# A change to a kernel

A Trainium2 kernel in Tile for eight cores. Each change is traced through the code before it is run; then its result is given, and at the end why.

## The inputs

From the reference program:

~~~python
D_MODEL = 2048
BATCH = 1
SEQ = 256
DEPTH = 1
CHUNK = 64
MIX_WIDTH = D_MODEL
RET_HEADS = 4
RET_DIM = MIX_WIDTH // 2 // RET_HEADS
RET_WIDTH = RET_HEADS * RET_DIM
ATT_Q_HEADS = 16
ATT_KV_HEADS = 2
ATT_GROUP = ATT_Q_HEADS // ATT_KV_HEADS
ATT_DIM = (MIX_WIDTH - RET_WIDTH) // ATT_Q_HEADS
ATT_WIDTH = ATT_Q_HEADS * ATT_DIM
ATT_KV_WIDTH = ATT_KV_HEADS * ATT_DIM
WINDOW = 128
WINDOW_CHUNKS = WINDOW // CHUNK
D_FF = 5632
CONV_WIDTH = 3
RET_ROT_BASE = 10000.0
EPS = 1e-6
IN_WIDTH = 4 * RET_WIDTH + ATT_WIDTH + 2 * ATT_KV_WIDTH
N_MOD = 6
kernel_name = "hybrid_retention_swa_convglu_adaln"
_drawn_inputs = setup_float32
def setup_float32(seed: int = 0) -> dict:
    key = jax.random.key(0)
    ks = jax.random.split(key, 20)
    f32 = jnp.float32
    n = lambda k, shape, s: jax.random.normal(k, shape, f32) * s
    return {
        "x": n(ks[0], (BATCH, SEQ, D_MODEL), 1.0),
        "c": n(ks[1], (BATCH, D_MODEL), 1.0),
        "w_ada": n(ks[2], (DEPTH, D_MODEL, N_MOD * D_MODEL), 0.5 * D_MODEL ** -0.5),
        "b_ada": n(ks[3], (DEPTH, N_MOD * D_MODEL), 0.02),
        "g_mix": 1.0 + n(ks[4], (DEPTH, D_MODEL), 0.05),
        "w_in": n(ks[5], (DEPTH, D_MODEL, IN_WIDTH), D_MODEL ** -0.5),
        "b_in": n(ks[6], (DEPTH, IN_WIDTH), 0.02),
        "sinks": n(ks[7], (DEPTH, ATT_Q_HEADS), 1.0),
        "w_out": n(ks[8], (DEPTH, MIX_WIDTH, D_MODEL), MIX_WIDTH ** -0.5),
        "g_ffn": 1.0 + n(ks[9], (DEPTH, D_MODEL), 0.05),
        "w_up": n(ks[10], (DEPTH, D_MODEL, 2 * D_FF), D_MODEL ** -0.5),
        "w_conv": n(ks[11], (DEPTH, CONV_WIDTH, D_FF), CONV_WIDTH ** -0.5),
        "b_conv": n(ks[12], (DEPTH, D_FF), 0.02),
        "w_down": n(ks[13], (DEPTH, D_FF, D_MODEL), D_FF ** -0.5),
        "w_final_ada": n(ks[14], (D_MODEL, 2 * D_MODEL), 0.5 * D_MODEL ** -0.5),
        "b_final_ada": n(ks[15], (2 * D_MODEL,), 0.02),
        "g_final": 1.0 + n(ks[16], (D_MODEL,), 0.05),
    }
def setup_float32(seed=0):
    import zlib
    import numpy as np
    out = dict(_drawn_inputs(seed))
    spreads = {}
    factors = {'g_mix': 4.289, 'b_in': 6.597, 'sinks': 8.0, 'g_ffn': 3.695, 'b_conv': 8.0}
    for name, (base, spread) in spreads.items():
        noise = np.random.default_rng([zlib.crc32(name.encode()), seed]).standard_normal(out[name].shape)
        drawn = base * np.exp(spread * noise) if base else spread * noise
        out[name] = __import__('jax').numpy.asarray(drawn.astype(out[name].dtype))
    for name, factor in factors.items():
        out[name] = (out[name] * factor).astype(out[name].dtype)
    return out
def setup_inputs():
    return {k: jnp.asarray(v).astype(jnp.bfloat16) for k, v in setup_float32(0).items()}
~~~

## The kernel

This version passes the check below. Parts that the changes do not touch are left out, as marked.

~~~python
import numpy as np
import ml_dtypes
import concourse.bass as bass
import concourse.tile as tile
from concourse import mybir
F32 = mybir.dt.float32
BF = mybir.dt.bfloat16
AF = mybir.ActivationFunctionType
ALU = mybir.AluOpType
AX = mybir.AxisListType
EIGHT = ("core_a", "core_b", "hbm")
EPS = 1e-6
def input_shard_spec():
    return {
        "x": (None, None, EIGHT),
        "g_mix": (None, EIGHT),
        "g_ffn": (None, EIGHT),
        "g_final": (EIGHT,),
        "w_out": (None, None, EIGHT),
        "w_conv": (None, None, EIGHT),
        "b_conv": (None, EIGHT),
        "w_down": (None, EIGHT, None),
    }
def _tables():
# ... lines 25 to 30 left out
    D = np.zeros((8, 128, 3, 128), np.float32)
# ... lines 32 to 50 left out
def kernel(tc, ins, outs):
    nc = tc.nc
    G = [list(range(8))]
    out = outs[0]
    T = _tables()
# ... lines 56 to 58 left out
    dt_idb = nc.inline_tensor(T["idb"], name="t_idb")
# ... lines 60 to 62 left out
    j = pid // 2
    with tc.sbuf_pool(name="sb", bufs=1) as sb, tc.sbuf_pool(name="wk", bufs=2) as wk, tc.sbuf_pool(
        name="adw", bufs=24
    ) as adw, tc.psum_pool(name="ps", bufs=1) as ps:
        def bank(shape, name, dt, tag, bufs):
            t = ps.tile([128, 512 * (4 // mybir.dt.size(dt))], dt, name=name, tag=tag, bufs=bufs)
            n = int(np.prod(shape[1:]))
            v = t[0 : shape[0], 0:n]
            return v if len(shape) == 2 else v.rearrange("p (a b) -> p a b", a=shape[1])
        def acc(shape, name, dt=F32):
            return bank(shape, name, dt, "acc", 6)
        def ms(shape, name, dt=F32):
            return bank(shape, name, dt, "ms", 2)
        cT = sb.tile([128, 16], BF, name="cT")
        nc.sync.dma_start(out=cT[:], in_=ins["c"][0, :].rearrange("(p k) -> p k", p=128))
        xo = sb.tile([128, 2, 256], BF, name="xo")
        nc.sync.dma_start(out=xo[:], in_=ins["x"][0].rearrange("(h p) c -> p h c", p=128))
        idb = sb.tile([128, 128], BF, name="idb")
        nc.scalar.dma_start(out=idb[:], in_=dt_idb[:, :])
        vrow = sb.tile([65, 2560], BF, name="vrow")
        voff = {}
        cur = {0: 0, 32: 0, 64: 0}
        def vload(name, src, n, a=None, pr=0):
            o = cur[pr]
            voff[name] = (pr, o)
            dst = vrow[pr : pr + 1, o : o + n]
            if a is not None:
                dst = dst.rearrange("o (a b) -> o a b", a=a)
            nc.gpsimd.dma_start(out=dst, in_=src)
            cur[pr] += n
        own = 256 * pid
        vload("b_ada", ins["b_ada"][0:1, :].rearrange("o (a b) -> o a b", a=6)[:, :, bass.ds(own, 256)], 1536, 6)
        vload("g_mix", ins["g_mix"][0:1, :], 256)
        off = [256 * j + 1024 * p2, 4096 + 256 * j - 2048 * p2, 5120 - p2 * (2048 - 256 * j)]
        for s in range(3):
            vload(f"b_in{s}", ins["b_in"][0:1, bass.ds(off[s], 256)], 256)
        vload("g_ffn", ins["g_ffn"][0:1, :], 256, pr=64)
        vload("w_conv", ins["w_conv"][0:1].rearrange("o k f -> o (k f)"), 2112, pr=32)
        vload("b_conv", ins["b_conv"][0:1, :], 704, pr=64)
        vload("g_fin", ins["g_final"][:].rearrange("(o f) -> o f", o=1), 256, pr=64)
        vload(
            "b_fin",
            ins["b_final_ada"][:].rearrange("(o a b) -> o a b", o=1, a=2)[:, :, bass.ds(own, 256)],
            512,
            2,
            64,
        )
        sinkr = sb.tile([1, 4], BF, name="sinkr")
        nc.gpsimd.dma_start(out=sinkr[:], in_=ins["sinks"][0:1, bass.ds(4 * j, 4)])
        wada = ins["w_ada"][0].rearrange("(p k) n -> p k n", p=128)
        wfin = ins["w_final_ada"].rearrange("(p k) n -> p k n", p=128)
        def ada_load(m):
            tiles = []
            for q in range(4):
                t = adw.tile([128, 4, 256], BF, name=f"ada{m}_{q}", tag="w2k")
                if m < 6:
                    src = wada[:, 4 * q : 4 * q + 4, bass.ds(m * 2048 + own, 256)]
                else:
                    src = wfin[:, 4 * q : 4 * q + 4, bass.ds((m - 6) * 2048 + own, 256)]
                nc.sync.dma_start(out=t[:], in_=src)
                tiles.append(t)
            return tiles
        adaw = {}
        adaw[1] = ada_load(1)
        adaw[0] = ada_load(0)
        idf = sb.tile([128, 128], F32, name="idf")
        nc.scalar.dma_start(out=idf[:], in_=dt_idf[:, :])
        rot = sb.tile([128, 2, 256], F32, name="rot")
        Dt = sb.tile([128, 3, 128], F32, name="Dt")
        sel = sb.tile([128, 128], BF, name="sel")
        win = {}
        def win_load(s):
            for q in range(4):
                t = adw.tile([128, 4, 256], BF, name=f"win{s}_{q}", tag="w2k")
                src = ins["w_in"][0].rearrange("(k p) n -> p k n", p=128)[:, 4 * q : 4 * q + 4, bass.ds(off[s], 256)]
                nc.sync.dma_start(out=t[:], in_=src)
                win[s, q] = t
        win_load(0)
        nc.sync.dma_start(out=rot[:], in_=dt_rot[:, :, :])
        win_load(1)
        nc.sync.dma_start(out=Dt[:], in_=dt_D[bass.ds(pid, 1)].rearrange("o p b t -> p (o b) t"))
        nc.sync.dma_start(out=sel[:], in_=dt_sel[bass.ds(pid, 1)].rearrange("o p t -> p (o t)"))
        win_load(2)
        wout = []
        for q in range(4):
            t = adw.tile([128, 4, 256], BF, name=f"wout{q}", tag="w2k")
            nc.sync.dma_start(out=t[:], in_=ins["w_out"][0].rearrange("(k p) n -> p k n", p=128)[:, 4 * q : 4 * q + 4, :])
            wout.append(t)
        adaw[2] = ada_load(2)
        adaw[4] = ada_load(4)
        adaw[3] = ada_load(3)
        GW = [384, 320]
        G0 = [0, 384]
        wup = {}
        wtail = sb.tile([128, 16, 128], BF, name="wtail")
        wupv = ins["w_up"][0].rearrange("(k p) n -> p k n", p=128)
        for g in range(2):
            for q in range(8):
                t = sb.tile([128, 2, 2, GW[g]], BF, name=f"wup{g}_{q}")
                for ab in range(2):
                    nc.sync.dma_start(
                        out=t[:, :, ab, :],
                        in_=wupv[:, 2 * q : 2 * q + 2, bass.ds(5632 * ab + G0[g] + 704 * pid, GW[g])],
                    )
                wup[g, q] = t
                if g == 1:
                    nc.gpsimd.tensor_copy(
                        out=wtail[:, 2 * q : 2 * q + 2, :].rearrange("p k (a f) -> p k a f", a=2), in_=t[:, :, :, 256:320]
                    )
        KT = [128] * 5 + [64]
        wdn = {}
        for k in range(6):
            for hh in range(2):
                t = adw.tile([128, 4, 256], BF, name=f"wdn{k}_{hh}", tag="w2k")
                v = t[0 : KT[k]].rearrange("p a b -> p (a b)")
                nc.sync.dma_start(out=v, in_=ins["w_down"][0, 128 * k : 128 * k + KT[k], 1024 * hh : 1024 * hh + 1024])
                wdn[k, hh] = v
        adaw[5] = ada_load(5)
        adaw[7] = ada_load(7)
        adaw[6] = ada_load(6)
        onesf = sb.tile([128, 128], F32, name="onesf")
        nc.vector.memset(onesf[:], 1.0)
        halff = sb.tile([128, 128], F32, name="halff")
        nc.vector.memset(halff[:], 0.5)
        negh = sb.tile([128, 1], F32, name="negh")
        nc.vector.memset(negh[:], -0.5)
        oneb = sb.tile([128, 1], BF, name="oneb")
        nc.vector.memset(oneb[:], 1.0)
        cth = sb.tile([128, 16], F32, name="cth")
        nc.scalar.activation(cth[:], cT[:], AF.Tanh, scale=0.5)
        cact2 = sb.tile([128, 16], F32, name="cact2")
        nc.vector.scalar_tensor_tensor(out=cact2[:], in0=cth[:], scalar=1.0, in1=cT[:], op0=ALU.add, op1=ALU.mult)
        cact = sb.tile([128, 16], BF, name="cact")
        nc.vector.tensor_scalar(out=cact[:], in0=cact2[:], scalar1=0.5, scalar2=None, op0=ALU.mult)
        sq1 = wk.tile([128, 256], BF, name="sq1", tag="sq1")
        ss1 = sb.tile([128, 2], F32, name="ss1")
        for h in range(2):
            nc.scalar.activation(sq1[:], xo[:, h, :], AF.Square, accum_out=ss1[:, h : h + 1])
        xT = sb.tile([128, 2, 256], BF, name="xT")
# ... lines 202 to 206 left out
        vcol = sb.tile([128, 64], F32, name="vcol")
# ... lines 208 to 210 left out
        pcol = {pr: acc([128, 20], f"pcol{pr}") for pr in base}
        def col(src, n=128):
            pr, src_ap = src
            c = ccur[pr]
            lc = c - base[pr]
            nc.tensor.matmul(pcol[pr][0:n, lc : lc + 1], src_ap, oneb[pr : pr + 1, 0:1], start=True, stop=True)
            ccur[pr] += 1
            return c
        def vsl(name, o, n=128):
            pr, v = voff[name]
            return pr, vrow[pr : pr + 1, v + o : v + o + n]
        def colcopy(pr, c0, c1):
            nc.vector.tensor_copy(out=vcol[:, c0:c1], in_=pcol[pr][:, c0 - base[pr] : c1 - base[pr]])
        C = {}
# ... lines 225 to 247 left out
        for pr, c in ((32, C["w_conv", 0, 0]), (32, C["w_conv", 1, 0]), (32, C["w_conv", 2, 0]), (64, C["b_conv", 0])):
# ... lines 249 to 252 left out
        onesrow = sb.tile([1, 128], BF, name="onesrow")
        nc.vector.memset(onesrow[:], 1.0)
        nc.tensor.matmul(psk[:], onesrow[:], sinkr[:], start=True, stop=True)
        sinkc = sb.tile([128, 4], F32, name="sinkc")
        nsink = sb.tile([128, 4], F32, name="nsink")
        nc.vector.tensor_copy(out=sinkc[:], in_=psk[:])
        nc.vector.tensor_scalar(out=nsink[:], in0=psk[:], scalar1=-1.0, scalar2=None, op0=ALU.mult)
        mod = sb.tile([128, 16], F32, name="mod")
        def ada(m):
            pm = ms([128, 2], f"pm{m}")
            for ct in range(2):
                for k in range(16):
                    nc.tensor.matmul(
                        pm[:, ct : ct + 1],
                        adaw[m][k // 4][:, k % 4, 128 * ct : 128 * ct + 128],
# ... lines 268 to 270 left out
                    )
            c0 = C["b_ada", m, 0]
            nc.vector.tensor_tensor(out=mod[:, 2 * m : 2 * m + 2], in0=pm[:], in1=vcol[:, c0 : c0 + 2], op=ALU.add)
        def gscale(m, gname):
            t = sb.tile([128, 2], F32, name=f"gs{m}")
            c0 = C[gname, 0]
            nc.vector.scalar_tensor_tensor(
                out=t[:], in0=mod[:, 2 * m : 2 * m + 2], scalar=1.0, in1=vcol[:, c0 : c0 + 2], op0=ALU.add, op1=ALU.mult
            )
            return t
        W = 132
        def allgather(src, shape, name, dt=BF, rep="R p c f -> S p R c f"):
            if len(shape) == 4 or shape[2] > 8:
                n = int(np.prod(shape[1:]))
                dst = sb.tile([128, 8 * 2 * W], BF, name=name, tag="ag", bufs=6)[:, 0:n]
                if len(shape) == 4:
                    dst = dst.rearrange("p (r c f) -> p r c f", r=8, c=2)
                else:
                    dst = dst.rearrange("p (r c) -> p r c", r=8)
            else:
                dst = sb.tile(shape, dt, name=name)
            with tc.collective(replica_groups=G, shared_outs=[dst[:]], sems=1) as cc:
                (r,) = cc.sems
                inc = cc.remote_dma_broadcast_einops(dst[:], src, remote_sem=r, repeat=rep)
                cc.wait_inc(r, inc, acquire=[dst[:]])
            return dst
        def msggather(msg, name):
            dst = sb.tile([128, 8 * 2 * W], BF, name=name, tag="ag", bufs=6)
            d32 = dst[:].bitcast(F32).rearrange("p (r c) -> p r c", r=8)
            with tc.collective(replica_groups=G, shared_outs=[d32], sems=1) as cc:
                (r,) = cc.sems
                inc = cc.remote_dma_broadcast_einops(
                    d32, msg[:].rearrange("p c f -> p (c f)").bitcast(F32), remote_sem=r, repeat="R p c -> S p R c"
                )
                cc.wait_inc(r, inc, acquire=[d32])
            return dst[:].rearrange("p (r c f) -> p r c f", r=8, c=2)
        def rstd_bcast(ssum, name, lhs, scale, dst=None):
            v = wk.tile([128, 1], F32, name=f"rv_{name}", tag="rv")
            nc.vector.tensor_scalar(out=v[:], in0=ssum, scalar1=scale, scalar2=EPS, op0=ALU.mult, op1=ALU.add)
            r = sb.tile([128, 1], F32, name=f"rr_{name}")
            nc.gpsimd.tensor_tensor(out=r[:], in0=v[:], in1=negh[:], op=ALU.pow)
            if lhs is None:
                return r
            d = wk.tile([128, 128], F32, name=f"rd_{name}", tag="rd")
            nc.vector.tensor_scalar(out=d[:], in0=idf[:], scalar1=r[:], scalar2=None, op0=ALU.mult)
            pb = ms([128, 128], f"pb_{name}")
            nc.tensor.matmul(pb[:], lhs[:], d[:], start=True, stop=True)
            if dst is None:
                dst = wk.tile([128, 128], F32, name=f"rb_{name}", tag="rb")
            nc.scalar.copy(out=dst[:], in_=pb[:])
            return dst
        ada(1)
        gs1 = gscale(1, "g_mix")
        ada(0)
        m1 = []
        for h in range(2):
            t = sb.tile([128, 2, W], BF, name=f"msg1_{h}")
            nc.vector.memset(t[:, :, 128:W], 0.0)
            for ct in range(2):
                nc.vector.tensor_scalar(
                    out=t[:, ct, 0:128], in0=xT[:, ct, 128 * h : 128 * h + 128], scalar1=gs1[:, ct : ct + 1], scalar2=None, op0=ALU.mult
                )
            if h == 0:
                nc.vector.tensor_copy(out=t[:, :, 128], in_=mod[:, 0:2])
            nc.vector.tensor_copy(out=t[:, 0, 130:132].bitcast(F32), in_=ss1[:, h : h + 1])
            m1.append(msggather(t, f"m1all{h}"))
        def sumsq(mall, name):
            s = wk.tile([128, 1], F32, name=f"sm_{name}", tag="sm")
            nc.vector.tensor_reduce(out=s[:], in_=mall[:, :, 0, 130:132].bitcast(F32).rearrange("p r o -> p (r o)"), axis=AX.X, op=ALU.add)
            return s
        rb1 = []
        for h in range(2):
            t = sb.tile([128, 128], F32, name=f"rb1_{h}")
            rstd_bcast(sumsq(m1[h], f"1{h}")[:], f"1{h}", onesf, 1.0 / 2048, dst=t)
            rb1.append(t)
        bias1 = sb.tile([128, 6], F32, name="bias1")
        def proj(s, h):
            p = acc([128, 2, W], f"pj{s}{h}")
            N = 129 if h == 0 else 128
            for o in range(2):
                for k in range(16):
                    w = win[s, k // 4]
                    if s == 0:
                        l = w[:, k % 4, :].rearrange("p (c two) -> p two c", two=2)[:, o, :]
                    else:
                        l = w[:, k % 4, 128 * o : 128 * o + 128]
                    nc.tensor.matmul(p[:, o, 0:N], l, m1[h][:, k // 2, k % 2, 0:N], start=k == 0, stop=k == 15)
            if h == 0:
                c0 = C["b_in", s, 0]
                nc.vector.tensor_tensor(out=bias1[:, 2 * s : 2 * s + 2], in0=p[:, :, 128], in1=vcol[:, c0 : c0 + 2], op=ALU.add)
            return p
        def rb_b(rb, n):
            return rb[:].unsqueeze(1).to_broadcast([128, n, 128])
        rq = sb.tile([128, 2, 256], BF, name="rq")
        def seg0(h):
            p = proj(0, h)
            t = wk.tile([128, 2, 128], F32, name=f"s0t{h}", tag="s0t")
            nc.vector.tensor_tensor(out=t[:], in0=p[:, :, 0:128], in1=rb_b(rb1[h], 2), op=ALU.mult)
            tok = slice(128 * h, 128 * h + 128)
            u = wk.tile([128, 4, 128], F32, name=f"s0u{h}", tag="s0u")
            for i, (a, b) in enumerate([(0, 0), (1, 1), (0, 1), (1, 0)]):
                nc.vector.scalar_tensor_tensor(
                    out=u[:, i, :], in0=t[:, a, :], scalar=bias1[:, a : a + 1], in1=rot[:, b, tok], op0=ALU.add, op1=ALU.mult
                )
            nc.vector.tensor_tensor(out=rq[:, 0, tok], in0=u[:, 0, :], in1=u[:, 1, :], op=ALU.subtract)
            nc.gpsimd.tensor_tensor(out=rq[:, 1, tok], in0=u[:, 2, :], in1=u[:, 3, :], op=ALU.add)
            return allgather(rq[:, :, tok], [128, 8, 2, 128], f"qall{h}")
        qall = [seg0(0), seg0(1)]
        s1t = sb.tile([128, 2, 256], BF, name="s1t")
        s2t = sb.tile([128, 2, 320], BF, name="s2t")
        nc.vector.memset(s2t[:, :, 0:64], 0.0)
        def seg12(s, h):
            p = proj(s, h)
            t = wk.tile([128, 2, 128], F32, name=f"s{s}t{h}", tag="s0t")
            nc.vector.tensor_tensor(out=t[:], in0=p[:, :, 0:128], in1=rb_b(rb1[h], 2), op=ALU.mult)
            for ct in range(2):
                dst = s1t[:, ct, 128 * h : 128 * h + 128] if s == 1 else s2t[:, ct, 64 + 128 * h : 192 + 128 * h]
                nc.scalar.activation(dst, t[:, ct, :], AF.Identity, bias=bias1[:, 2 * s + ct : 2 * s + ct + 1])
        seg12(1, 0)
        seg12(1, 1)
# ... lines 391 to 396 left out
        vn = sb.tile([128, 2, 256], BF, name="vn")
        kd = sb.tile([128, 320], BF, name="kd")
        mixs = []
        qsel = sb.tile([128, 2, 256], BF, name="qsel")
        kr = rq
        def mixer(h):
            tok = slice(128 * h, 128 * h + 128)
            both = sb.tile([128, 2, 2, 128], BF, name=f"both{h}")
# ... lines 405 to 412 left out
            vw = wk.tile([128, 2, 64], BF, name=f"vw{h}", tag="vw")
            nc.vector.tensor_copy(out=vw[:], in_=pv[:])
            S = [acc([128, 2, 128], f"S{h}{hb}") for hb in range(2)]
# ... lines 416 to 426 left out
            mx = wk.tile([128, 2, 2], F32, name=f"mx{h}", tag="mx")
# ... lines 428 to 432 left out
            ngm = wk.tile([128, 4], F32, name=f"ngm{h}", tag="ngm")
            nc.vector.scalar_tensor_tensor(out=ngm[:], in0=mxf, scalar=-0.125, in1=nsink[:], op0=ALU.mult, op1=ALU.min)
            P = wk.tile([128, 4, 128], BF, name=f"P{h}", tag="P")
            den = wk.tile([128, 4], F32, name=f"den{h}", tag="den")
# ... lines 437 to 440 left out
            es = wk.tile([128, 4], F32, name=f"es{h}", tag="es")
# ... lines 442 to 444 left out
            rden = wk.tile([128, 4], F32, name=f"rden{h}", tag="rden")
# ... lines 446 to 450 left out
            PT = wk.tile([128, 4, 128], BF, name=f"PT{h}", tag="PT")
# ... lines 452 to 478 left out
            ST = wk.tile([128, 2, 128], BF, name=f"ST{h}", tag="ST")
            b0 = blocks[0][1]
            nc.vector.tensor_tensor(out=ST[:, 0:nb, :], in0=pst[:], in1=Dt[:, b0 : b0 + nb, :], op=ALU.mult)
            pro = acc([128, 2, 128], f"pro{h}")
            for ct in range(2):
                for i, (sblk, _) in enumerate(blocks):
                    nc.tensor.matmul(
                        pro[:, ct, :], vn[:, sblk, 128 * ct : 128 * ct + 128], ST[:, i, :], start=i == 0, stop=i == nb - 1
                    )
            sq = wk.tile([128, 2, 128], BF, name=f"rsq{h}", tag="rsq")
            nc.scalar.activation(sq[:], pro[:], AF.Square)
            pss = ms([128, 1], f"pss{h}")
            for ct in range(2):
                nc.tensor.matmul(pss[:], sq[:, ct, :], oneb[:], start=ct == 0, stop=ct == 1)
            rb = rstd_bcast(pss[:], f"ro{h}", halff, 1.0 / 256)
            g = s2t[:, :, 64 + 128 * h : 192 + 128 * h]
            tg = wk.tile([128, 2, 128], BF, name=f"tg{h}", tag="tg")
            nc.scalar.activation(tg[:], g, AF.Tanh, scale=0.5)
            gg = wk.tile([128, 2, 128], F32, name=f"gg{h}", tag="gg")
            nc.vector.scalar_tensor_tensor(out=gg[:], in0=tg[:], scalar=1.0, in1=g, op0=ALU.add, op1=ALU.mult)
            nc.vector.tensor_tensor(out=gg[:], in0=gg[:], in1=rb_b(rb, 2), op=ALU.mult)
            nc.vector.tensor_tensor(out=both[:, 1], in0=pro[:], in1=gg[:], op=ALU.mult)
            mine = sb.tile([128, 2, 128], BF, name=f"mixm{h}")
            nc.vector.tensor_copy(out=mine[:], in_=both[:, bass.ds(p2, 1)].rearrange("p o c t -> p (o c) t"))
            return allgather(mine[:], [128, 8, 2, 128], f"mixall{h}")
        x2 = sb.tile([128, 2, 256], F32, name="x2")
        m2 = [None, None]
        def outproj(h, mixall):
            tok = slice(128 * h, 128 * h + 128)
            p = acc([128, 2, 128], f"pw{h}")
            order = [(R, ct) for R in range(8) for ct in range(2)]
            for o in range(2):
                for i, (R, ct) in enumerate(order):
                    k = (R // 2) * 2 + ct + (0 if R % 2 else 8)
                    nc.tensor.matmul(
                        p[:, o, :], wout[k // 4][:, k % 4, 128 * o : 128 * o + 128], mixall[:, R, ct, :], start=i == 0, stop=i == 15
                    )
            msg = sb.tile([128, 2, W], BF, name=f"msg2_{h}")
            nc.vector.memset(msg[:, :, 128:W], 0.0)
            sq = wk.tile([128, 2, 128], BF, name=f"sq2{h}", tag="rsq")
            for ct in range(2):
                nc.vector.scalar_tensor_tensor(
                    out=x2[:, ct, tok], in0=p[:, ct, :], scalar=mod[:, 4 + ct : 5 + ct], in1=xT[:, ct, tok], op0=ALU.mult, op1=ALU.add
                )
                nc.vector.tensor_scalar(out=msg[:, ct, 0:128], in0=x2[:, ct, tok], scalar1=gs2[:, ct : ct + 1], scalar2=None, op0=ALU.mult)
            nc.scalar.activation(sq[:], x2[:, :, tok], AF.Square)
            pss = ms([128, 1], f"pss2{h}")
            for ct in range(2):
                nc.tensor.matmul(pss[:], sq[:, ct, :], oneb[:], start=ct == 0, stop=ct == 1)
            if h == 0:
                nc.vector.tensor_copy(out=msg[:, :, 128], in_=mod[:, 6:8])
            nc.vector.tensor_copy(out=msg[:, 0, 130:132].bitcast(F32), in_=pss[:])
            m2[h] = msggather(msg, f"m2all{h}")
        mixA = mixer(0)
        mixB = mixer(1)
        outproj(0, mixA)
        outproj(1, mixB)
        abuf = sb.tile([128, 6, 258], BF, name="abuf")
        glu = sb.tile([128, 6, 256], BF, name="glu")
        biasu = sb.tile([128, 12], F32, name="biasu")
        cst = sb.tile([128, 6], F32, name="cst")
        wsum = sb.tile([128, 6], F32, name="wsum")
        cw = [C["w_conv", k, 0] for k in range(3)]
        nc.vector.tensor_tensor(out=wsum[:], in0=vcol[:, cw[0] : cw[0] + 6], in1=vcol[:, cw[1] : cw[1] + 6], op=ALU.add)
        nc.vector.tensor_tensor(out=wsum[:], in0=wsum[:], in1=vcol[:, cw[2] : cw[2] + 6], op=ALU.add)
        rb2 = []
        def wupg(h, g):
            N = 129 if h == 0 else 128
            tok = slice(128 * h, 128 * h + 128)
            pa = acc([128, 3, W], f"pa{h}{g}")
            nb = 3 if g == 0 else 2
            pb = acc([128, 3, W], f"pbb{h}{g}")
            for i in range(3):
                for k in range(16):
                    w = wup[g, k // 2]
                    l = w[:, k % 2, 0, 128 * i : 128 * i + 128] if (g == 0 or i < 2) else wtail[:, k, :]
                    nc.tensor.matmul(pa[:, i, 0:N], l, m2[h][:, k // 2, k % 2, 0:N], start=k == 0, stop=k == 15)
                if i < nb:
                    for k in range(16):
                        w = wup[g, k // 2]
                        nc.tensor.matmul(
                            pb[:, i, 0:N], w[:, k % 2, 1, 128 * i : 128 * i + 128], m2[h][:, k // 2, k % 2, 0:N], start=k == 0, stop=k == 15
                        )
            f0 = 3 * g
            if h == 0:
                nc.vector.tensor_copy(out=biasu[:, f0 : f0 + nb], in_=pa[:, 0:nb, 128])
                nc.vector.tensor_copy(out=biasu[:, 6 + f0 : 6 + f0 + nb], in_=pb[:, 0:nb, 128])
                if g == 1:
                    nc.vector.tensor_copy(out=biasu[0:64, 5:6], in_=pa[0:64, 2, 128:129])
                    nc.vector.tensor_copy(out=biasu[0:64, 11:12], in_=pa[64:128, 2, 128:129])
                for (pr, fs) in ([(128, slice(f0, f0 + 3))] if g == 0 else [(128, slice(3, 5)), (64, slice(5, 6))]):
                    cb = C["b_conv", 0]
                    nc.vector.tensor_tensor(out=cst[0:pr, fs], in0=biasu[0:pr, fs], in1=wsum[0:pr, fs], op=ALU.mult)
                    nc.vector.tensor_tensor(
                        out=cst[0:pr, fs], in0=cst[0:pr, fs], in1=vcol[0:pr, cb + fs.start : cb + fs.stop], op=ALU.add
                    )
                    for z in range(2):
# ... lines 576 to 579 left out
            bb = wk.tile([128, 3, 128], F32, name=f"bb{h}{g}", tag="bb")
# ... lines 581 to 586 left out
            cv = wk.tile([128, 3, 128], F32, name=f"cv{h}{g}", tag="cv")
            th = wk.tile([128, 3, 128], BF, name=f"th{h}{g}", tag="th")
            for i in range(3):
# ... lines 590 to 599 left out
                for k in (1, 0):
                    nc.vector.scalar_tensor_tensor(
# ... lines 602 to 605 left out
                        op0=ALU.mult,
                        op1=ALU.add,
                    )
                nc.scalar.activation(th[0:pr, i, :], cv[0:pr, i, :], AF.Tanh, scale=0.5)
                nc.vector.scalar_tensor_tensor(
                    out=cv[0:pr, i, :], in0=bb[0:pr, i, :], scalar=biasu[0:pr, 6 + f : 7 + f], in1=cv[0:pr, i, :], op0=ALU.add, op1=ALU.mult
                )
                nc.vector.scalar_tensor_tensor(
                    out=glu[0:pr, f, tok], in0=th[0:pr, i, :], scalar=1.0, in1=cv[0:pr, i, :], op0=ALU.add, op1=ALU.mult
                )
        def wdown(h):
            tok = slice(128 * h, 128 * h + 128)
            part = sb.tile([128, 8 * 2 * W], BF, name=f"part{h}", tag="ag", bufs=6)[:, 0:2048].rearrange(
                "p (o t) -> p o t", o=16
            )
            for qd in range(4):
                p = acc([128, 4, 128], f"pd{h}{qd}")
                for i in range(4):
                    o = 4 * qd + i
                    for k in range(6):
                        nc.tensor.matmul(
                            p[:, i, :], wdn[k, o // 8][:, 128 * (o % 8) : 128 * (o % 8) + 128], glu[0 : KT[k], k, tok], start=k == 0, stop=k == 5
                        )
                if qd % 2 == 0:
                    nc.vector.tensor_copy(out=part[:, 4 * qd : 4 * qd + 4, :], in_=p[:])
                else:
                    nc.scalar.copy(out=part[:, 4 * qd : 4 * qd + 4, :], in_=p[:])
            red = sb.tile([128, 2, 128], BF, name=f"red{h}")
            with tc.collective(replica_groups=G, shared_outs=[red[:]], shared_ins=[part[:]], sems=1) as cc:
                (r,) = cc.sems
                inc = cc.remote_dma_broadcast_einops(
                    red[:], part[:], remote_sem=r, reduce="R p (S c) t -> S p c t", op=ALU.add
                )
                cc.wait_inc(r, inc, acquire=[red[:]], acquire_for_writing=[part[:]])
            return red
        hg = sb.tile([128, 2], F32, name="hg")
        fsb = sb.tile([128, 256], F32, name="fsb")
        def final(h, red, gs3):
            tok = slice(128 * h, 128 * h + 128)
            x3 = wk.tile([128, 2, 128], F32, name=f"x3{h}", tag="x3")
            x3s = wk.tile([128, 2, 128], BF, name=f"x3s{h}", tag="x3s")
            sq = wk.tile([128, 2, 128], BF, name=f"sq3{h}", tag="rsq")
            for ct in range(2):
                nc.vector.scalar_tensor_tensor(
                    out=x3[:, ct, :], in0=red[:, ct, :], scalar=hg[:, ct : ct + 1], in1=x2[:, ct, tok], op0=ALU.mult, op1=ALU.add
                )
            nc.scalar.activation(sq[:], x3[:], AF.Square)
            pss = ms([128, 1], f"pss3{h}")
            for ct in range(2):
                nc.tensor.matmul(pss[:], sq[:, ct, :], oneb[:], start=ct == 0, stop=ct == 1)
            ss = wk.tile([128, 1], F32, name=f"ss3{h}", tag="ss3")
            nc.vector.tensor_copy(out=ss[:], in_=pss[:])
            ssall = allgather(ss[:], [128, 8, 1], f"ssall{h}", F32, "R p c -> S p R c")
            pt = ms([128, 256], f"pt3{h}", BF)
            for ct in range(2):
                nc.vector.tensor_scalar(out=x3s[:, ct, :], in0=x3[:, ct, :], scalar1=gs3[:, ct : ct + 1], scalar2=None, op0=ALU.mult)
                nc.tensor.transpose(pt[:, 128 * ct : 128 * ct + 128], x3s[:, ct, :], idb[:])
            sm = wk.tile([128, 1], F32, name=f"sm3{h}", tag="sm")
            nc.vector.tensor_reduce(out=sm[:], in_=ssall[:].rearrange("p r o -> p (r o)"), axis=AX.X, op=ALU.add)
            r = rstd_bcast(sm[:], f"3{h}", None, 1.0 / 2048)
            y = sb.tile([128, 256], BF, name=f"y{h}")
            nc.vector.scalar_tensor_tensor(out=y[:], in0=pt[:], scalar=r[:], in1=fsb[:], op0=ALU.mult, op1=ALU.add)
            yall = allgather(y[:], [128, 8, 256], f"yall{h}", BF, "R p c -> S p R c")
            with tc.If(pid == 0):
                nc.sync.dma_start(out=out[0, tok, :], in_=yall[:].rearrange("p r c -> p (r c)"))
        for h in range(2):
            t = sb.tile([128, 128], F32, name=f"rb2_{h}")
            rstd_bcast(sumsq(m2[h], f"2{h}")[:], f"2{h}", onesf, 1.0 / 2048, dst=t)
            rb2.append(t)
            wupg(h, 0)
            wupg(h, 1)
        ada(5)
        ada(7)
        ada(6)
        nc.vector.tensor_scalar(out=hg[:], in0=mod[:, 10:12], scalar1=0.5, scalar2=None, op0=ALU.mult)
        gs3 = gscale(7, "g_fin")
        pf = ms([128, 256], "pf")
        for ct in range(2):
            d = wk.tile([128, 128], F32, name=f"fd{ct}", tag="rd")
            nc.vector.tensor_scalar(out=d[:], in0=idf[:], scalar1=mod[:, 12 + ct : 13 + ct], scalar2=None, op0=ALU.mult)
            nc.tensor.matmul(pf[:, 128 * ct : 128 * ct + 128], onesf[:], d[:], start=True, stop=True)
        nc.vector.tensor_copy(out=fsb[:], in_=pf[:])
        redA = wdown(0)
        redB = wdown(1)
        final(0, redA, gs3)
        final(1, redB, gs3)
~~~

## The check

Each version is built for the chip and then run in the instruction-level simulator with its race detector on. The run must end, and the outputs must be finite and agree with the reference within bounds. A version can fail by a data race, a semaphore race, a deadlock, NaN or inf, wrong values, a read of memory that it has not written, or a refusal by the build. The simulator fills memory that was never written with NaN and refuses most reads of bytes that still belong to an earlier tile. Tile gives a tile its slot at its first write; tiles of one tag take their slots in the order in which the code first writes them, while other ready work may be reordered; a deadlock over slots is found when the kernel is built.

## Change 1, to the kernel above

~~~diff
--- before.py
+++ after.py
@@ -1,3 +1,4 @@
+import contextlib
 import numpy as np
 import ml_dtypes
 import concourse.bass as bass
@@ -82,20 +83,20 @@
         vrow = sb.tile([65, 2560], BF, name="vrow")
         voff = {}
         cur = {0: 0, 32: 0, 64: 0}
-        def vload(name, src, n, a=None, pr=0):
+        def vload(name, src, n, a=None, pr=0, eng=None):
             o = cur[pr]
             voff[name] = (pr, o)
             dst = vrow[pr : pr + 1, o : o + n]
             if a is not None:
                 dst = dst.rearrange("o (a b) -> o a b", a=a)
-            nc.gpsimd.dma_start(out=dst, in_=src)
+            (eng or nc.gpsimd).dma_start(out=dst, in_=src)
             cur[pr] += n
         own = 256 * pid
-        vload("b_ada", ins["b_ada"][0:1, :].rearrange("o (a b) -> o a b", a=6)[:, :, bass.ds(own, 256)], 1536, 6)
-        vload("g_mix", ins["g_mix"][0:1, :], 256)
+        vload("b_ada", ins["b_ada"][0:1, :].rearrange("o (a b) -> o a b", a=6)[:, :, bass.ds(own, 256)], 1536, 6, eng=nc.scalar)
+        vload("g_mix", ins["g_mix"][0:1, :], 256, eng=nc.scalar)
         off = [256 * j + 1024 * p2, 4096 + 256 * j - 2048 * p2, 5120 - p2 * (2048 - 256 * j)]
         for s in range(3):
-            vload(f"b_in{s}", ins["b_in"][0:1, bass.ds(off[s], 256)], 256)
+            vload(f"b_in{s}", ins["b_in"][0:1, bass.ds(off[s], 256)], 256, eng=nc.scalar)
         vload("g_ffn", ins["g_ffn"][0:1, :], 256, pr=64)
         vload("w_conv", ins["w_conv"][0:1].rearrange("o k f -> o (k f)"), 2112, pr=32)
         vload("b_conv", ins["b_conv"][0:1, :], 704, pr=64)
@@ -165,17 +166,15 @@
                         in_=wupv[:, 2 * q : 2 * q + 2, bass.ds(5632 * ab + G0[g] + 704 * pid, GW[g])],
                     )
                 wup[g, q] = t
-                if g == 1:
-                    nc.gpsimd.tensor_copy(
-                        out=wtail[:, 2 * q : 2 * q + 2, :].rearrange("p k (a f) -> p k a f", a=2), in_=t[:, :, :, 256:320]
-                    )
         KT = [128] * 5 + [64]
         wdn = {}
         for k in range(6):
             for hh in range(2):
                 t = adw.tile([128, 4, 256], BF, name=f"wdn{k}_{hh}", tag="w2k")
-                v = t[0 : KT[k]].rearrange("p a b -> p (a b)")
-                nc.sync.dma_start(out=v, in_=ins["w_down"][0, 128 * k : 128 * k + KT[k], 1024 * hh : 1024 * hh + 1024])
+                v = t[:].rearrange("p a b -> p (a b)")
+                if k == 5:
+                    nc.vector.memset(v[64:128], 0.0)
+                nc.sync.dma_start(out=v[0 : KT[k]], in_=ins["w_down"][0, 128 * k : 128 * k + KT[k], 1024 * hh : 1024 * hh + 1024])
                 wdn[k, hh] = v
         adaw[5] = ada_load(5)
         adaw[7] = ada_load(7)
@@ -279,31 +278,23 @@
             )
             return t
         W = 132
-        def allgather(src, shape, name, dt=BF, rep="R p c f -> S p R c f"):
-            if len(shape) == 4 or shape[2] > 8:
-                n = int(np.prod(shape[1:]))
-                dst = sb.tile([128, 8 * 2 * W], BF, name=name, tag="ag", bufs=6)[:, 0:n]
-                if len(shape) == 4:
-                    dst = dst.rearrange("p (r c f) -> p r c f", r=8, c=2)
-                else:
-                    dst = dst.rearrange("p (r c) -> p r c", r=8)
-            else:
-                dst = sb.tile(shape, dt, name=name)
-            with tc.collective(replica_groups=G, shared_outs=[dst[:]], sems=1) as cc:
-                (r,) = cc.sems
-                inc = cc.remote_dma_broadcast_einops(dst[:], src, remote_sem=r, repeat=rep)
-                cc.wait_inc(r, inc, acquire=[dst[:]])
+        def agbuf(name):
+            return sb.tile([128, 8 * 2 * W], BF, name=name, tag="ag", bufs=8)
+        def gather(dst, src, rep="R p c -> S p R c"):
+            r = sems.pop(0)
+            inc = cc.remote_dma_broadcast_einops(dst, src, remote_sem=r, repeat=rep)
+            cc.wait_inc(r, inc, acquire=[dst])
+        def msggather(msg, buf):
+            gather(buf[:].bitcast(F32).rearrange("p (r c) -> p r c", r=8), msg[:].rearrange("p c f -> p (c f)").bitcast(F32))
+            return buf[:].rearrange("p (r c f) -> p r c f", r=8, c=2)
+        def halfgather(src, buf):
+            dst = buf[:, 0:2048].rearrange("p (r c f) -> p r c f", r=8, c=2)
+            gather(dst, src, "R p c f -> S p R c f")
             return dst
-        def msggather(msg, name):
-            dst = sb.tile([128, 8 * 2 * W], BF, name=name, tag="ag", bufs=6)
-            d32 = dst[:].bitcast(F32).rearrange("p (r c) -> p r c", r=8)
-            with tc.collective(replica_groups=G, shared_outs=[d32], sems=1) as cc:
-                (r,) = cc.sems
-                inc = cc.remote_dma_broadcast_einops(
-                    d32, msg[:].rearrange("p c f -> p (c f)").bitcast(F32), remote_sem=r, repeat="R p c -> S p R c"
-                )
-                cc.wait_inc(r, inc, acquire=[d32])
-            return dst[:].rearrange("p (r c f) -> p r c f", r=8, c=2)
+        bufs1 = [agbuf(f"ag{i}") for i in range(8)]
+        stack = contextlib.ExitStack()
+        cc = stack.enter_context(tc.collective(replica_groups=G, shared_outs=[t[:] for t in bufs1], sems=8))
+        sems = list(cc.sems)
         def rstd_bcast(ssum, name, lhs, scale, dst=None):
             v = wk.tile([128, 1], F32, name=f"rv_{name}", tag="rv")
             nc.vector.tensor_scalar(out=v[:], in0=ssum, scalar1=scale, scalar2=EPS, op0=ALU.mult, op1=ALU.add)
@@ -333,7 +324,7 @@
             if h == 0:
                 nc.vector.tensor_copy(out=t[:, :, 128], in_=mod[:, 0:2])
             nc.vector.tensor_copy(out=t[:, 0, 130:132].bitcast(F32), in_=ss1[:, h : h + 1])
-            m1.append(msggather(t, f"m1all{h}"))
+            m1.append(msggather(t, bufs1[h]))
         def sumsq(mall, name):
             s = wk.tile([128, 1], F32, name=f"sm_{name}", tag="sm")
             nc.vector.tensor_reduce(out=s[:], in_=mall[:, :, 0, 130:132].bitcast(F32).rearrange("p r o -> p (r o)"), axis=AX.X, op=ALU.add)
@@ -374,7 +365,7 @@
                 )
             nc.vector.tensor_tensor(out=rq[:, 0, tok], in0=u[:, 0, :], in1=u[:, 1, :], op=ALU.subtract)
             nc.gpsimd.tensor_tensor(out=rq[:, 1, tok], in0=u[:, 2, :], in1=u[:, 3, :], op=ALU.add)
-            return allgather(rq[:, :, tok], [128, 8, 2, 128], f"qall{h}")
+            return halfgather(rq[:, :, tok], bufs1[2 + h])
         qall = [seg0(0), seg0(1)]
         s1t = sb.tile([128, 2, 256], BF, name="s1t")
         s2t = sb.tile([128, 2, 320], BF, name="s2t")
@@ -500,7 +491,7 @@
             nc.vector.tensor_tensor(out=both[:, 1], in0=pro[:], in1=gg[:], op=ALU.mult)
             mine = sb.tile([128, 2, 128], BF, name=f"mixm{h}")
             nc.vector.tensor_copy(out=mine[:], in_=both[:, bass.ds(p2, 1)].rearrange("p o c t -> p (o c) t"))
-            return allgather(mine[:], [128, 8, 2, 128], f"mixall{h}")
+            return halfgather(mine[:], bufs1[4 + h])
         x2 = sb.tile([128, 2, 256], F32, name="x2")
         m2 = [None, None]
         def outproj(h, mixall):
@@ -528,13 +519,15 @@
             if h == 0:
                 nc.vector.tensor_copy(out=msg[:, :, 128], in_=mod[:, 6:8])
             nc.vector.tensor_copy(out=msg[:, 0, 130:132].bitcast(F32), in_=pss[:])
-            m2[h] = msggather(msg, f"m2all{h}")
+            m2[h] = msggather(msg, bufs1[6 + h])
         mixA = mixer(0)
         mixB = mixer(1)
         outproj(0, mixA)
         outproj(1, mixB)
+        stack.close()
         abuf = sb.tile([128, 6, 258], BF, name="abuf")
         glu = sb.tile([128, 6, 256], BF, name="glu")
+        nc.vector.memset(glu[64:128, 5, :], 0.0)
         biasu = sb.tile([128, 12], F32, name="biasu")
         cst = sb.tile([128, 6], F32, name="cst")
         wsum = sb.tile([128, 6], F32, name="wsum")
@@ -542,9 +535,21 @@
         nc.vector.tensor_tensor(out=wsum[:], in0=vcol[:, cw[0] : cw[0] + 6], in1=vcol[:, cw[1] : cw[1] + 6], op=ALU.add)
         nc.vector.tensor_tensor(out=wsum[:], in0=wsum[:], in1=vcol[:, cw[2] : cw[2] + 6], op=ALU.add)
         rb2 = []
+        hg = sb.tile([128, 2], F32, name="hg")
+        def late_views():
+            part = [agbuf(f"part{h}")[:, 0:2048].rearrange("p (o t) -> p o t", o=16) for h in range(2)]
+            yall = [agbuf(f"yall{h}")[:, 0:2048].rearrange("p (r c) -> p r c", r=8) for h in range(2)]
+            red = [sb.tile([128, 2, 128], BF, name=f"red{h}") for h in range(2)]
+            ssa = [sb.tile([128, 8, 1], F32, name=f"ssa{h}") for h in range(2)]
+            return part, yall, red, ssa
         def wupg(h, g):
             N = 129 if h == 0 else 128
             tok = slice(128 * h, 128 * h + 128)
+            if h == 0 and g == 1:
+                for q in range(8):
+                    nc.vector.tensor_copy(
+                        out=wtail[:, 2 * q : 2 * q + 2, :].rearrange("p k (a f) -> p k a f", a=2), in_=wup[1, q][:, :, :, 256:320]
+                    )
             pa = acc([128, 3, W], f"pa{h}{g}")
             nb = 3 if g == 0 else 2
             pb = acc([128, 3, W], f"pbb{h}{g}")
@@ -615,30 +620,24 @@
                 )
         def wdown(h):
             tok = slice(128 * h, 128 * h + 128)
-            part = sb.tile([128, 8 * 2 * W], BF, name=f"part{h}", tag="ag", bufs=6)[:, 0:2048].rearrange(
-                "p (o t) -> p o t", o=16
-            )
             for qd in range(4):
                 p = acc([128, 4, 128], f"pd{h}{qd}")
                 for i in range(4):
                     o = 4 * qd + i
                     for k in range(6):
                         nc.tensor.matmul(
-                            p[:, i, :], wdn[k, o // 8][:, 128 * (o % 8) : 128 * (o % 8) + 128], glu[0 : KT[k], k, tok], start=k == 0, stop=k == 5
+                            p[:, i, :], wdn[k, o // 8][:, 128 * (o % 8) : 128 * (o % 8) + 128], glu[:, k, tok], start=k == 0, stop=k == 5
                         )
                 if qd % 2 == 0:
-                    nc.vector.tensor_copy(out=part[:, 4 * qd : 4 * qd + 4, :], in_=p[:])
+                    nc.vector.tensor_copy(out=part[h][:, 4 * qd : 4 * qd + 4, :], in_=p[:])
                 else:
-                    nc.scalar.copy(out=part[:, 4 * qd : 4 * qd + 4, :], in_=p[:])
-            red = sb.tile([128, 2, 128], BF, name=f"red{h}")
-            with tc.collective(replica_groups=G, shared_outs=[red[:]], shared_ins=[part[:]], sems=1) as cc:
-                (r,) = cc.sems
-                inc = cc.remote_dma_broadcast_einops(
-                    red[:], part[:], remote_sem=r, reduce="R p (S c) t -> S p c t", op=ALU.add
-                )
-                cc.wait_inc(r, inc, acquire=[red[:]], acquire_for_writing=[part[:]])
-            return red
-        hg = sb.tile([128, 2], F32, name="hg")
+                    nc.scalar.copy(out=part[h][:, 4 * qd : 4 * qd + 4, :], in_=p[:])
+            r = sems.pop(0)
+            inc = cc.remote_dma_broadcast_einops(
+                red[h][:], part[h], remote_sem=r, reduce="R p (S c) t -> S p c t", op=ALU.add
+            )
+            cc.wait_inc(r, inc, acquire=[red[h][:]], acquire_for_writing=[part[h]])
+            return red[h]
         fsb = sb.tile([128, 256], F32, name="fsb")
         def final(h, red, gs3):
             tok = slice(128 * h, 128 * h + 128)
@@ -655,7 +654,8 @@
                 nc.tensor.matmul(pss[:], sq[:, ct, :], oneb[:], start=ct == 0, stop=ct == 1)
             ss = wk.tile([128, 1], F32, name=f"ss3{h}", tag="ss3")
             nc.vector.tensor_copy(out=ss[:], in_=pss[:])
-            ssall = allgather(ss[:], [128, 8, 1], f"ssall{h}", F32, "R p c -> S p R c")
+            ssall = ssa[h]
+            gather(ssall[:], ss[:])
             pt = ms([128, 256], f"pt3{h}", BF)
             for ct in range(2):
                 nc.vector.tensor_scalar(out=x3s[:, ct, :], in0=x3[:, ct, :], scalar1=gs3[:, ct : ct + 1], scalar2=None, op0=ALU.mult)
@@ -665,9 +665,9 @@
             r = rstd_bcast(sm[:], f"3{h}", None, 1.0 / 2048)
             y = sb.tile([128, 256], BF, name=f"y{h}")
             nc.vector.scalar_tensor_tensor(out=y[:], in0=pt[:], scalar=r[:], in1=fsb[:], op0=ALU.mult, op1=ALU.add)
-            yall = allgather(y[:], [128, 8, 256], f"yall{h}", BF, "R p c -> S p R c")
+            gather(yall[h], y[:])
             with tc.If(pid == 0):
-                nc.sync.dma_start(out=out[0, tok, :], in_=yall[:].rearrange("p r c -> p (r c)"))
+                nc.sync.dma_start(out=out[0, tok, :], in_=yall[h].rearrange("p r c -> p (r c)"))
         for h in range(2):
             t = sb.tile([128, 128], F32, name=f"rb2_{h}")
             rstd_bcast(sumsq(m2[h], f"2{h}")[:], f"2{h}", onesf, 1.0 / 2048, dst=t)
@@ -685,7 +685,15 @@
             nc.vector.tensor_scalar(out=d[:], in0=idf[:], scalar1=mod[:, 12 + ct : 13 + ct], scalar2=None, op0=ALU.mult)
             nc.tensor.matmul(pf[:, 128 * ct : 128 * ct + 128], onesf[:], d[:], start=True, stop=True)
         nc.vector.tensor_copy(out=fsb[:], in_=pf[:])
+        part, yall, red, ssa = late_views()
+        cc = stack.enter_context(
+            tc.collective(
+                replica_groups=G, shared_outs=[*yall, *[t[:] for t in red], *[t[:] for t in ssa]], shared_ins=part, sems=6
+            )
+        )
+        sems = list(cc.sems)
         redA = wdown(0)
         redB = wdown(1)
         final(0, redA, gs3)
         final(1, redB, gs3)
+        stack.close()
~~~

### Trace

1. The hunks in diff order.
- `contextlib` is imported.
- `vload` gains `eng`. The `b_ada`, `g_mix` and `b_in` loads into `vrow` row 0 go to the scalar queue.
- The `wtail` copies by gpsimd are removed. `wdn` views span 128 partitions, with a Vector memset of rows 64:128 for k=5 (tag `w2k`, 24 slots).
- `allgather` is replaced by `agbuf` (tag `ag`, 6 to 8 slots), `gather`, `msggather` and `halfgather`. One collective with 8 outs and 8 semaphores is opened, and closed after `outproj(1, mixB)`.
- m1, q, mix and m2 gathers use `bufs1[0..7]`.
- `glu[64:128, 5, :]` is zeroed, `hg` moves, and `late_views` is added.
- `wtail` is copied by Vector inside `wupg(0, 1)`.
- `wdown` uses 128-row operands and a preallocated `part[h]` and `red[h]`. `final` uses `ssa[h]` and `yall[h]`.
- A second collective with six outs, `shared_ins=part` and 6 semaphores is opened before `wdown(0)`.

2. Small loads. Does any `vrow` range change? `o = cur[pr]` is unchanged: `b_ada` 0:1536, `g_mix` 1536:1792, `b_in` 1792:2560, which ends exactly at the row's 2560 elements. These are plain bf16 copies, and the Trainium skill allows a plain copy from ACT through HWDGE. The dynamic offsets use `pid`, `j` and `p2`; the definitions of `pid` and `p2` are left out. Sync, gpsimd and Vector already use values from them, and nothing printed restricts the scalar engine. Tile orders the later column matmuls behind these writes.

3. The padded `wdn`. For k=5, `nc.vector.memset(v[64:128], 0.0)` writes 64 partitions of 1024 bf16, and the DMA writes `v[0:64]`. Together they cover 128 rows. For k=0..4 the DMA covers all 128. The other operand, `glu[:, 5, tok]`, has rows 64:128 zeroed, and the gate loop writes only rows 0:64 there. The extra products are 0 times 0, so no NaN enters.

4. Can the memset hold Vector for ever on a slot? The `w2k` count is: adaw1 and adaw0 take 8, win takes 12 (20), wout takes 4 (24), adaw2, adaw4 and adaw3 take 12 (36), then wdn. `wdn5_0` is tile 46 counting from zero, so it needs 23 earlier releases. They come from weights read through `outproj`, whose Vector work comes later in the code. The memset is not ready until the slot is free, and other ready Vector work may be taken first. None of the work through `outproj` reads wdn. No cycle closes. The last ada6 tile, number 59, needs 36 releases, all from weights used before the final stage.

5. `wtail`. In `wupg(0, 1)` the eight copies q=0..7 write k rows 0..15 and both 64-column halves, before the i=2 matmuls read `wtail[:, k, :]`. `wupg(1, 1)` reads the same bytes. `wup[1, q]` is loaded by its two DMAs and is never recycled. The copy is SBUF to SBUF, bf16, with three free dimensions. The removed gpsimd copies had no explicit wait. This closes.

6. Space. `ag` grows by 2 × 4224 = 8448 bytes. Main items per partition: wup 24576 + 20480, w2k 49152, ag 33792, wk about 29700, and the remaining sb tiles about 43100. That is near 200.8 thousand bytes, against about 208 KiB. Roughly 12 KB remain, more than the threshold that calls for an exact sum. Unseen tiles in left-out lines would have to exceed that.

7. First collective's semaphores. `sems` has 8 entries. The pops are m1 h=0,1 (entries 0, 1), q (2, 3), mix (4, 5), m2 (6, 7). Each semaphore serves one gather and one `wait_inc`, so two increments never share one. Could a peer's push land in a buffer still in use? Each `bufs1[i]` is named in `shared_outs` at opening and is received into once. No earlier tile of tag `ag` exists: eight tiles, eight slots. The message view is 8 × 2 × 132 bf16 = 2112 elements = 1056 fp32, the whole buffer. The half views use 0:2048, and the readers use the same views. Nothing is read past 2048 in q or mix buffers.

8. Sources of the pushes. msg1, mixm, msg2 and y have separate names per h. `ss` has two slots for two uses. `rq` has the alias `kr = rq`, and the mixer lines that may use it are left out; nothing printed rewrites it. Name lookup is sound too: `cc`, `sems`, `part`, `red`, `yall` and `ssa` belong to `kernel`, are assigned before the calls that read them, and `late_views` keeps its own locals.

9. Late tiles. part0, part1, yall0 and yall1 are the ninth to twelfth `ag` tiles, so they need four of the eight slots back. The readers of the q, mix and m2 buffers are all before the second opening, and none depends on a late tile. Any order among these four fits. The pops are 0 and 1 for `wdown`, then 2 and 3 for `final(0)`, 4 and 5 for `final(1)`: six, one gather each.

10. Who writes `part` before it is offered? Before the change, `wdown` ran its four `part` copies first, and only then opened `tc.collective(... shared_outs=[red[:]], shared_ins=[part[:]], sems=1)`. Now the opening comes first, with `shared_ins=part`, at a point where neither tile has had any write. The first write is `nc.vector.tensor_copy(out=part[h][:, 4 * qd : 4 * qd + 4, :], in_=p[:])` at h=0, qd=0, inside the open collective. The scalar copies at qd=1 and 3 follow.

11. Do peers read `part`? `reduce="R p (S c) t -> S p c t"` sums over R, every core's `part`, into each S's `red`: output (p, c, t) on core S needs rows 2S and 2S+1 of all eight cores. The wait carries `acquire_for_writing=[part[h]]`, which makes sense only if peers can still be reading `part` until then. So `shared_ins` declares memory that others read. What tells core 3 that core 5's `part[0]` is complete? Collectives have ready signals that peers wait for. In the old order the opening followed the copies, and could carry that dependency.

12. In the new order, the opening cannot depend on copies traced later. The issuing core's own DMA is ordered after its own `part[h]` writes as a local read. Nothing printed orders it after a peer's writes: there is no semaphore between the peer's last copy (qd=3, scalar) and the reduction. The wait on `r` comes after the transfer. The same holds for h=1.

13. Could the DMA call itself signal readiness, or could the reduction be a push of local data? Then the local dependency would suffice and the order would hold. The Trainium skill does not say how this collective hands over its inputs; it says that DMA engines do not wait on semaphores, and that any wait happens on the issuing sequencer beforehand. No printed line shows such a signal from the peer. The suspicion stays open, leaning to a fault.

14. The remainder. `yall` and `ssa` are only received into, once each, after opening. The `tc.If(pid == 0)` with its store now lies inside the open collective, after `gather(yall[h], y[:])` has waited; it touches no semaphore of the collective.

15. Weighing. The arithmetic, slots, counts and space close. The one serious place is `shared_ins=part` opened before `part` is written, so peers may read bytes that the owning core writes with nothing ordering the two. If that holds, a race between a peer's reduction read and the local `part` copy is met first; an unwritten read is the neighbouring form. If the call itself does the handover, the version passes. The forecast is a data race, with considerable weight on a pass.

Verdict before the run: it fails with a data race (chance of passing: 42 in 100).

### Result

The version failed with a data race.

~~~text
concourse.bass_interp.WorkerRaceCondition: Worker process crashed during simulation: 1 (exit code 1), 2 (exit code 1), 3 (exit code 1), 5 (exit code 1), 6 (exit code 1), 7 (exit code 1), 8 (exit code 1)
Worker 1 raised bass_rust.RaceCondition: Multi-core race on part0_1806: prior op issued by core 0, current op issued by core 3 (detected on core 0)
READ(part0_1806) without proper synchronization with prior op WRITE(part0_1806) which is core 0 Activation instruction #69, but this READ is only synchronized with core 0 Activation instructions through #42.
Prior Instruction I-1867 : ACT TensorCopy wait:S[PE_88]>=1045 out=[dt.bfloat16@part0_1806_set+512:[[2112, 128], [1, 512]]] in=[dt.float32@pd01_1842_set:[[512, 128], [1, 512]]]  update:S[Activation_88]++1 layer=timed_kernel
Current Instruction I-1920 :  PL RemoteDMABroadcastHostgenTriggerAnt wait:S[monotonic_255]>=R[Pool_monotonic_255_cnt] out=[dt.bfloat16@red0_1810_set:[[256, 128], [1, 256]]] in=[dt.bfloat16@part0_1806_set:[[2112, 128], [1, 2048]]] contiguous_bytes=512 remote_sem=101 remote_sem_name=collective_0_88 local_sem_update=SyncUpdate(sync_type='semaphore', id=130, ant_name='DMAHOSTGEN2_88', update_mode='sem-add-imm', update_value=16, update_reg=None) src_stride_d=512 src_stride_i=262144 src_stride_j=0 dst_stride_s=0 dst_stride_i=262144 dst_stride_j=0 dim_i=128 dim_j=1 dst_shared=False cce=1 cce_dtype=6  [cut]
Prior Instruction Traceback:
File "kernel.py", line 695, in kernel
redA = wdown(0)
File "kernel.py", line 634, in wdown
nc.scalar.copy(out=part[h][:, 4 * qd : 4 * qd + 4, :], in_=p[:])
Current Instruction Traceback:
File "kernel.py", line 695, in kernel
redA = wdown(0)
~~~

## Trying a fix

Steps 10 to 12 found this: the opening with shared_ins=part precedes the copies. Core 3 reads core 0's part0 while ordered only through Activation #42; the pd01 copy (h=0, qd=1) is #69. The opening must follow every copy, for part1 too.

~~~diff
--- before.py
+++ after.py
@@ -633,4 +633,5 @@
                 else:
                     nc.scalar.copy(out=part[h][:, 4 * qd : 4 * qd + 4, :], in_=p[:])
+        def reduce_part(h):
             r = sems.pop(0)
             inc = cc.remote_dma_broadcast_einops(
@@ -687,4 +688,6 @@
         nc.vector.tensor_copy(out=fsb[:], in_=pf[:])
         part, yall, red, ssa = late_views()
+        wdown(0)
+        wdown(1)
         cc = stack.enter_context(
             tc.collective(
@@ -693,6 +696,6 @@
         )
         sems = list(cc.sems)
-        redA = wdown(0)
-        redB = wdown(1)
+        redA = reduce_part(0)
+        redB = reduce_part(1)
         final(0, redA, gs3)
         final(1, redB, gs3)
~~~

Both parts are fully written before the one late collective opens, so its readiness covers all eight copies and every pull follows it. Six semaphores and six pops remain, in the same order. The ag tiles are still first written as part0, part1, yall0, yall1, all with slots to reuse, and space is unchanged. What remains is a second race that the crash hid, perhaps in the ssa or yall pushes or the store inside the open collective; that seems unlikely. Chance of passing: 84 in 100.

The patched version passed the check.

The run confirms that opening after the copies orders the peers' reads of both parts; the patched version was not run on a chip. The patch cures the fault. "The opening must follow every copy" is too strong: a collective for each `h`, opened after that half's four copies, would also do. With the single late opening kept, the patch gives up any overlap of the `part[0]` pull with `wdown(1)`.

## Why change 1 failed

With `reduce=`, each receiver pulls its slice from all eight cores' sources, so the order against a peer's write has to come from the peer, before the pull. In the earlier kernel `wdown` filled `part` first and opened its collective afterwards, so the opening carried that order. `cc.wait_inc` cannot supply it: `remote_sem` counts the peers' reads before `part` may be rewritten.

On a chip the harm is real, though not run: core 3 can pull `part0` before core 0 has written it and add stale bytes, since nothing holds it back.

The trace in hindsight. Steps 10 to 12 decided it. The runs settle the doubt left in step 13: the reduction is a pull, and the call does not hand over a peer's copies made after the opening. The patched version keeps that call and passes with the opening moved behind the copies.

Step 14 says that the store comes "after `gather(yall[h], y[:])` has waited". `cc.wait_inc`, as called here, executes nothing; the store itself waits, as a later read of the acquired buffer. So the last clause, "it touches no semaphore of the collective", is false too: the store waits for the count on that gather's semaphore. This did not affect the result.

The recounts hold: `vrow` ends at 2560, `wdn5_0` is tile 46 and needs 23 releases, and there are six pops. Step 8 rests partly on left-out mixer lines, and the space total of step 6 is approximate.

To carry over. For each `reduce=`, check that every core's source is fully written before the opening of its collective, or that something else orders each peer's pull after those writes, because receivers pull it from their peers. Moving an opening earlier, so that it spans several transfers, can take that order away.
